# A change to a kernel

A Trainium2 kernel in raw Bass. Each change is traced through the code before it is run; then its result is given, and at the end why.

## The inputs

From the reference program:

~~~python
D_MODEL = 1024
BATCH = 1
SEQ = 512
DEPTH = 2
DEC_BATCH = 8
DEC_SEQ = 1
PAST_LEN = 256
PAGE_SIZE = 128
HEAD_DIM = 64
A_WIDTH = D_MODEL // 2
A_HEADS = A_WIDTH // HEAD_DIM
A_KV_HEADS = A_HEADS // 4
KV_WIDTH = A_KV_HEADS * HEAD_DIM
CMP_BLOCK = 32
CMP_STRIDE = CMP_BLOCK // 2
SEL_BLOCK = 64
SEL_TOP = 16
WINDOW = 512
FORCE_SCORE = 1.0e4
ROT_DIM = HEAD_DIM // 4
ROPE_THETA = 500000.0
B_WIDTH = D_MODEL // 4
CONV_W = 31
C_WIDTH = D_MODEL // 4
C_HEADS = C_WIDTH // HEAD_DIM
LORA_W = 32
LORA_A = 32
LORA_G = 64
RW_SPLITS = (C_WIDTH, C_WIDTH, C_WIDTH, LORA_W, LORA_A, LORA_G)
RW_COLS = sum(RW_SPLITS)
IN_SPLITS = (A_WIDTH,) + (KV_WIDTH,) * 6 + (3 * A_HEADS, B_WIDTH, B_WIDTH, RW_COLS)
IN_COLS = sum(IN_SPLITS)
D_FF = 11 * D_MODEL // 4
RMS_EPS = 1e-6
LN_EPS = 1e-5
GN_EPS = 64e-5
kernel_name = 'nsa_conv_rwkv7_hybrid_step'
~~~

The reference program's inputs, by name, type and shape:

~~~text
x_prompt: float32 [1, 512, 1024]
x_sample: float32 [8, 1, 1024]
cache_cmp_k: float32 [2, 20, 128, 2, 64]
cache_cmp_v: float32 [2, 20, 128, 2, 64]
cache_sel_k: float32 [2, 20, 128, 2, 64]
cache_sel_v: float32 [2, 20, 128, 2, 64]
cache_win_k: float32 [2, 8, 256, 2, 64]
cache_win_v: float32 [2, 8, 256, 2, 64]
state_conv: float32 [2, 8, 30, 256]
state_shift: float32 [2, 8, 896]
state_wkv: float32 [2, 8, 4, 64, 64]
page_table: int32 [8, 2]
w_in: float32 [2, 1024, 2712]
w_out: float32 [2, 1024, 1024]
norms: float32 [2, 6, 1024]
grp_norm: float32 [2, 1024]
ffn_gate: float32 [2, 2, 1024, 2816]
ffn_up: float32 [2, 2, 1024, 2816]
ffn_down: float32 [2, 2, 2816, 1024]
cmp_pe: float32 [2, 2, 32, 64]
cmp_w: float32 [2, 2, 2048, 64]
conv_w: float32 [2, 31, 256]
conv_b: float32 [2, 256]
conv_ln_g: float32 [2, 256]
conv_ln_b: float32 [2, 256]
conv_pw: float32 [2, 256, 256]
conv_pw_b: float32 [2, 256]
rw_mu: float32 [2, 896]
rw_w0: float32 [2, 256]
rw_w2: float32 [2, 32, 256]
rw_a0: float32 [2, 256]
rw_a2: float32 [2, 32, 256]
rw_g2: float32 [2, 64, 256]
rw_kk: float32 [2, 256]
rw_ka: float32 [2, 256]
rw_rk: float32 [2, 4, 64]
rw_ln_w: float32 [2, 256]
rw_ln_b: float32 [2, 256]
~~~

## The kernel

This version passes the check below. Parts that the changes do not touch are left out, as marked.

~~~python
# ... lines 1 to 6 stand in the diff
I32 = mybir.dt.int32
ALU = mybir.AluOpType
ACT = mybir.ActivationFunctionType
X = mybir.AxisListType.X
P = 128
DEPTH, D, SEQ, DEC = 2, 1024, 512, 8
TOK = SEQ + DEC
# ... lines 14 to 16 left out
FC = DFF // P
HD = 64
NQ, NKV = 8, 2
QT = SEQ // P
# ... lines 21 to 86 left out
UK = 8
U_UP = (0, 100)
U_DN = (44, 144)
U_IN, U_OUT, U_END = 68, 90, 168
# ... lines 91 to 97 stand in the diff
    "pool_stage": ("wc_zero", "qz_ready"),
}
SIGNALS = (
    "act_stage act_step ah_ready akv_mm akv_out bonus_in bonus_mm bonus_used cg_sig cmean cmp_out const_in "
    "conv_in conv_state_out conv_state_t croot csq cvar de_ready decayed dm_ready do_ready dp_ready dpt_out "
    "dpt_ready ds_ready dve_stage dve_step dx_mm f_half f_out fa_out fb_mm fb_out fn_ready fq_ready froot fs_done "
    "gD_in gm_ready gmean gr_ready groot gsq gu_used gvar h_ready hh_out hi_ready hq_ready hroot hs_used kd_out "
    "kd_t kkroot kksq kkss kpage_in lo_ready lora_in lora_mm lora_out lora_w_in mat_mm mats_ready mh_ready "
    "ml_ready nat_full0 nat_full1 nat_full2 nat_full3 nm_ready norms_in o_mm o_out o_used odroot om_ready "
    "osq_ready oss_ready ot_ready p_exp p_used page_in pe_in pool_stage pool_step pt_a pt_d pt_ready pv_ready "
    "pw_in pw_ready qr_ready r_ready r_used recip rest_in rope_in rot_ready rot_used rows_st rw_in s_ready sd_in "
# ... lines 109 to 133 stand in the diff
    def up(self, name, k=1):
        self.n[name] = self.n.get(name, 0) + k
        return self.n[name]
    def at(self, name):
        return self.n.get(name, 0)
def trunk(nc, a, o):
    es = ExitStack()
    with es:
# ... lines 142 to 144 left out
        def S(name):
            return sems[name]
        reached = {}
        lay = [0]
        def at(name, n):
            return n + PER[name] * lay[0]
        def stage(name):
            group = next(g for g, names in MILESTONES.items() if name in names)
            return S(group), MILESTONES[group].index(name) + 1 + lay[0] * len(MILESTONES[group])
        def reach(name):
            sem, n = stage(name)
# ... lines 156 to 161 left out
        ps = es.enter_context(nc.psum_tensor("ps", [P, 8, 512], F32))
# ... lines 163 to 181 left out
        big = over("big", at_a, 0, [P, FC * TOK])
        mix = over("mix", at_a, FC * TOK, [P, FC * TOK])
# ... lines 184 to 203 left out
        bones = cst[:, C_BONES:C_BONES + P]
        def halves(v):
            return v.rearrange("p (h n) -> p h n", h=2)
        def pair(b):
            return ps[:, b:b + 2, 0:HALF]
        def chain(eng, name, tally):
            def link(ins):
                ins.then_inc(S(name), 1)
                eng.wait_ge(S(name), at(name, tally.up(name)))
# ... lines 213 to 220 left out
        def mm_tokens(pe, bank, w, x, first, last):
            for h in range(2):
                ins = pe.matmul(ps[:, bank + h, 0:HALF], w, x[:, h * HALF:(h + 1) * HALF], start=first, stop=last)
            return ins
# ... lines 225 to 391 left out
        T_CV, T_CG, T_KC, T_VC, T_GT, T_KS, T_VS, T_KW, T_Q, T_VW, T_RW = 0, 2, 4, 5, 6, 7, 8, 9, 10, 14, 15
        ROW_TILES = (T_KC, T_VC, T_KS, T_VS, T_KW, T_VW)
        NPROJ = 22
# ... lines 395 to 399 left out
        def sp_slot(sp, u, j=None):
# ... lines 401 to 404 left out
        def sp_unit(sp, u, src, nk=UK, j=None):
# ... lines 406 to 517 left out
        def dve_out(dve, e, f, link=None):
# ... lines 519 to 677 left out
        def sp_project(sp, T, l):
# ... lines 679 to 682 left out
            for n in range(2):
                sp.dma_start(cst_in[:, n, :], a["state_conv"][L, 4 * n:4 * n + 4]
                             .rearrange("a b j n -> (a b j) n")).then_inc(S("conv_in"), 16)
# ... lines 686 to 689 left out
            sp.dma_start(rope, a["rope"]).then_inc(S("rope_in"), 16)
            for c in range(6, 9):
                sp_win_unit(sp, l, c)
            sp.wait_ge(S("conv_state_t"), at("conv_state_t", 1))
            sp.dma_start(pw, a["conv_pw"][L].rearrange("a (k p) n -> p (a k) n", p=P)).then_inc(S("pw_in"), 16)
            for c in range(9, NPROJ):
                sp_win_unit(sp, l, c)
            sp.wait_ge(S("unit_done"), at("unit_done", U_IN + NPROJ))
            sp.dma_start(shn, a["state_shift"][L].rearrange("a b n -> (a b) n")).then_inc(S("rw_in"), 16)
            for v in range(2):
                for g in range(2):
                    sp.dma_start(peN[:, v, g * HD:(g + 1) * HD], a["cmp_pe"][L, v].rearrange("a j d -> (a j) d"))\
                        .then_inc(S("pe_in"), 16)
            for name, r0, r1 in (("rw_w2", 0, 32), ("rw_a2", 32, 64), ("rw_g2", 64, 128)):
                sp.dma_start(lora[r0:r1, :], a[name][L].rearrange("a r n -> (a r) n")).then_inc(S("lora_w_in"), 16)
            sp_pages(sp, l, ("cmp_v",), (page_v,), "vpage_in")
        def pe_project(pe, T):
            for c in range(4, NPROJ):
                if c == 5:
                    pe_conv_state_in(pe)
                pe.wait_ge(S("p_used"), at("p_used", c - 1 if c >= 6 else c - 3))
                pe_unit(pe, U_IN + c, 2 * (c % 2), xnH, xnL)
                if c == 17:
                    pe_turn(pe, 0, 1)
                elif c == 19:
                    pe_conv_mean(pe, T)
# ... lines 716 to 726 stand in the diff
            for n in range(2):
                for t in range(2):
                    ins = pe.transpose(ps[:, 4, t * 240 + n * 120:t * 240 + n * 120 + 120],
                                       cst_in[:, n, t * P:(t + 1) * P], ident[0:120, 0:120])
            ins.then_inc(S("conv_state_t"), 1)
        def pe_turn(pe, first, last):
            for n in range(first, last):
                b = 6 if n < 2 else 2 * (n % 2)
                if n == 0:
                    pe.wait_ge(S("p_used"), at("p_used", 10))
# ... lines 737 to 744 stand in the diff
                    .then_inc(S("rot_ready"), 1)
        def pe_rows(pe, first, last):
            for i in range(first, last):
                m = P if i < QT else DEC
                b = 4 + 2 * (i % 2)
                if i == 0:
                    pe.wait_ge(S("p_used"), at("p_used", T_VW + 1))
                    pe.wait_ge(S("qr_ready"), at("qr_ready", 2))
                    pe.wait_ge(S("croot"), at("croot", 1))
                if i >= 2:
                    pe.wait_ge(S("r_used"), at("r_used", 2 * (i - 1)))
                for n in range(6):
                    pe.transpose(ps[0:m, b + n // 4, n % 4 * P:(n % 4 + 1) * P], proj[:, ROW_TILES[n], i * P:i * P + m],
                                 ident)
                pe.transpose(ps[0:m, b + 1, 256:256 + 3 * NQ], proj[0:3 * NQ, T_GT, i * P:i * P + m],
                             ident[0:3 * NQ, 0:3 * NQ]).then_inc(S("r_ready"), 1)
        ROT_TILES = (T_KS, T_KW, T_Q, T_Q + 1, T_Q + 2, T_Q + 3)
        def act_project(act, T, link):
            for c in range(2, NPROJ):
                if c + 2 < NPROJ:
                    act_unit(act, U_IN + c + 2)
                if c == 3:
                    act.wait_ge(S("p_used"), at("p_used", 4))
                    act.activation(sg[:, :, :], proj[:, T_CG:T_CG + 2, :], ACT.Sigmoid).then_inc(S("cg_sig"), 1)
# ... lines 769 to 819 left out
                dve.tensor_tensor(dst, dst, rtq[:, n % 2, :], ALU.add).then_inc(S("qr_ready"), 1)
# ... lines 821 to 827 left out
                pool.tensor_tensor(rtq[:, n % 2, :], proj[:, t, :], rope[:, 0, :], ALU.mult).then_inc(S("x_cos"), 1)
        def sp_rows_out(sp, T, l):
            L = slice(l, l + 1)
            names = ("cmp_k", "cmp_v", "sel_k", "sel_v", "win_k", "win_v")
            sp.wait_ge(S("r_used"), at("r_used", 2 * (QT + 1)))
            for n, name in enumerate(names):
                sp.dma_start(o[f"p_{name}"][L].rearrange("a b (i p) g d -> p (a b i) (g d)", p=P),
                             rows[:, 0:QT, n * P:(n + 1) * P]).then_inc(S("rows_st"), 16)
                if n < 4:
                    dst = o[f"s_{name}"][L].rearrange("a b t g d -> (a b t) (g d)")
                else:
                    dst = o[f"s_{name}"][L, :, PAST - 1].rearrange("a b g d -> (a b) (g d)")
                    src = a[f"cache_{name}"][L, :, 1:PAST].rearrange("a b t g d -> (a b) (t g d)")
                    sp.dma_start(o[f"s_{name}"][L, :, 0:PAST - 1].rearrange("a b t g d -> (a b) (t g d)"), src)\
                        .then_inc(S("rows_st"), 16)
                sp.dma_start(dst, rows[0:DEC, QT, n * P:(n + 1) * P]).then_inc(S("rows_st"), 16)
        def dve_conv_in(dve, T, link):
            dve.wait_ge(S("conv_state_t"), at("conv_state_t", 1))
            dve.tensor_copy(uD[:, :, :, 0:CW - 1].rearrange("p t b j -> p (t b) j"),
                            ps[:, 4, 0:480].rearrange("p (x j) -> p x j", j=CW - 1)).then_inc(S("conv_state_out"), 1)
            link(dve.memset(uP[:, :, 0:CW - 1], 0.0))
            dve.wait_ge(S("cg_sig"), at("cg_sig", 1))
            link(dve.tensor_tensor(uP[:, :, CW - 1:CW - 1 + SEQ], proj[:, T_CV:T_CV + 2, 0:SEQ], sg[:, :, 0:SEQ], ALU.mult))
            dve.tensor_tensor(uD[:, :, :, CW - 1], proj[:, T_CV:T_CV + 2, SEQ:TOK], sg[:, :, SEQ:TOK], ALU.mult)\
                .then_inc(S("u_ready"), 1)
            dve.wait_ge(S("u_ready"), at("u_ready", 1))
            dve.wait_ge(S("conv_state_out"), at("conv_state_out", 1))
        def dve_conv_taps(dve, T, first, last):
            for n in range(first, last):
# ... lines 857 to 859 left out
                if j == 0:
                    dve.tensor_scalar(cT[:, t, 0:SEQ], x, w, vec[:, V_CB + t:V_CB + t + 1], ALU.mult, ALU.add)\
                        .then_inc(S("tap"), 1)
                else:
                    dve.wait_ge(S("tap"), at("tap", n - 1))
                    dve.scalar_tensor_tensor(out=cT[:, t, 0:SEQ], in0=x, scalar=w, in1=cT[:, t, 0:SEQ],
                                             op0=ALU.mult, op1=ALU.add).then_inc(S("tap"), 1)
        def dve_conv_end(dve, T, link):
            dve.wait_ge(S("tap"), at("tap", 2 * CW))
            taps = vec[:, V_CW:V_CW + 2 * CW].rearrange("p (j t) -> p t j", t=2).unsqueeze(2)\
                .broadcast_to((P, 2, DEC, CW))
            for t in range(2):
                link(dve.tensor_tensor(dtmp[:, t], uD[:, t], taps[:, t], ALU.mult))
                link(dve.tensor_reduce(cT[:, t, SEQ:TOK], dtmp[:, t], X, ALU.add))
                link(dve.tensor_scalar(cT[:, t, SEQ:TOK], cT[:, t, SEQ:TOK], vec[:, V_CB + t:V_CB + t + 1], None,
                                       ALU.add))
            dve.sem_inc(reach("conv_ready"), 1)
# ... lines 877 to 883 stand in the diff
            for t in range(7):
                pe.transpose(ps[0:DEC + 1, 7 if t < 4 else 0, (t % 4) * P:(t % 4 + 1) * P],
                             proj[:, T_RW + t, SEQ - 1:TOK], ident)
            pe.wait_ge(S("pe_in"), at("pe_in", 64))
            for v in range(2):
                pe.transpose(ps[:, 0, 384 + v * CB:384 + (v + 1) * CB], peN[:, v, :], ident[0:CB, 0:CB])
            pe.wait_ge(S("rw_in"), at("rw_in", 16))
# ... lines 891 to 893 left out
            ins.then_inc(S("state_t"), 1)
        def act_conv_state(act, T, link):
            act.wait_ge(S("state_t"), at("state_t", 1))
# ... lines 897 to 902 left out
            act.sem_inc(reach("state_rows"), 1)
        def sp_state_out(sp, T, l):
            L = slice(l, l + 1)
            sp.wait_ge(*stage("state_rows"))
            for dst, src in ((o["p_conv"][L].rearrange("a b j n -> (a b j) n"), cout[0:CW - 1, 0:256]),
# ... lines 908 to 912 left out
                sp.dma_start(dst, src).then_inc(S("state_st"), 16)
        def dve_conv_centre(dve, T, link):
            dve.wait_ge(S("cmean"), at("cmean", 1))
# ... lines 916 to 919 left out
            dve.sem_inc(reach("c_centered"), 1)
        def dve_conv_scale(dve, T, link):
# ... lines 922 to 927 left out
            dve.sem_inc(reach("c_scaled"), 1)
        def dve_conv_bias(dve, T, link):
            dve.wait_ge(S("pw_ready"), at("pw_ready", 1))
            for t in range(2):
                ins = dve.tensor_scalar(halves(cT[:, t, :]), pair(4 - 2 * t), vec[:, V_PWB + t:V_PWB + t + 1], None,
                                        ALU.add)
            link(ins)
            dve.sem_inc(reach("ob_ready"), 1)
        def dve_conv_merge(dve, T, link):
            dve.wait_ge(S("croot"), at("croot", 2))
# ... lines 938 to 943 left out
            dve.sem_inc(reach("conv_done"), 1)
        def act_conv_square(act, T, link):
            act.wait_ge(*stage("c_centered"))
            link(act.activation(sg[:, :, :], cT[:, :, :], ACT.Square))
            act.sem_inc(S("csq"), 1)
        def act_conv_root(act, T):
            act.wait_ge(S("cvar"), at("cvar", 1))
            act.activation(halves(cr[:, :]), pair(4), ACT.Sqrt, scale=1 / 256,
                           bias=cst[:, C_EPS + 1:C_EPS + 2]).then_inc(S("croot"), 1)
        def act_conv_silu(act, T, link):
            act.wait_ge(*stage("c_scaled"))
            for t in range(2):
                ins = act.activation(sg[:, t, :], cT[:, t, :], ACT.Silu, bias=vec[:, V_CLB + t:V_CLB + t + 1])
            link(ins)
            act.sem_inc(reach("c_act"), 1)
        def act_conv_sum(act, T, link):
# ... lines 960 to 965 stand in the diff
        def pe_conv_mean(pe, T):
            pe.wait_ge(*stage("conv_ready"))
            pe.wait_ge(S("conv_state_out"), at("conv_state_out", 1))
            for t in range(2):
                ins = mm_tokens(pe, 4, ones, cT[:, t, :], t == 0, t == 1)
            ins.then_inc(S("cmean"), 1)
        def pe_conv_var(pe, T):
            pe.wait_ge(S("csq"), at("csq", 1))
            for t in range(2):
                ins = mm_tokens(pe, 4, ones, sg[:, t, :], t == 0, t == 1)
            ins.then_inc(S("cvar"), 1)
        def pe_conv_pw(pe, T):
            pe.wait_ge(S("pw_in"), at("pw_in", 16))
            pe.wait_ge(*stage("c_act"))
            pe.wait_ge(S("r_used"), at("r_used", 2 * (QT + 1)))
            pe.wait_ge(S("rot_used"), at("rot_used", 6))
            for m in range(2):
                for t in range(2):
                    ins = mm_tokens(pe, 4 - 2 * m, pw[:, t, m * P:(m + 1) * P], sg[:, t, :], t == 0, t == 1)
            ins.then_inc(S("pw_ready"), 1)
        def pe_conv_sum(pe, T):
            pe.wait_ge(S("csq"), at("csq", 2))
            for t in range(2):
                ins = mm_tokens(pe, 2, ones, sg[:, t, :], t == 0, t == 1)
            ins.then_inc(S("cvar"), 1)
# ... lines 991 to 1031 left out
        def sp_compress_w(sp, T, l, v):
# ... lines 1033 to 1036 left out
            for g in range(2):
                sp.dma_start(wc[g * HD:(g + 1) * HD, :, g * HD:(g + 1) * HD], a["cmp_w"][slice(l, l + 1), v]
                             .rearrange("a (j d) e -> d (a j) e", d=HD)).then_inc(S("wc_in"), 16)
        def pool_compress_zero(pool, T, link):
            pool.wait_ge(S("unit_done"), at("unit_done", U_IN))
            link(pool.memset(big[:, 0:CB * P], 0.0))
            pool.sem_inc(reach("wc_zero"), 1)
        def by_phase(v):
            return v.rearrange("p (n s) -> p s n", s=CS)
        def pool_compress(pool, T, link):
            pool.wait_ge(S("unit_done"), at("unit_done", U_IN + NPROJ))
            for v in range(2):
                if v:
                    pool.wait_ge(S("win_ready"), at("win_ready", v))
                pool.tensor_copy(xc[:, :, 0:SEQ // CS], by_phase(proj[:, T_KC + v, 0:SEQ])).then_inc(S("xc_p"), 1)
                if v == 0:
                    pool.wait_ge(*stage("state_rows"))
                pool.tensor_copy(xc[:, :, XCOLS // CS:NB], by_phase(peT[:, v, :])).then_inc(S("xc_p"), 1)
        XB = (0, 1, 6, 7)
        def pe_compress_t(pe, T, v):
            if v == 0:
                pe.wait_ge(S("kpage_in"), at("kpage_in", DEC * NPAGE * 16))
                pe.wait_ge(*stage("state_rows"))
                pe.wait_ge(S("rot_used"), at("rot_used", 6))
            else:
                pe.wait_ge(S("vpage_in"), at("vpage_in", DEC * NPAGE * 16))
                pe.wait_ge(S("xc_a"), at("xc_a", 1))
                pe.wait_ge(S("xc_d"), at("xc_d", 1))
            for x in range(DEC * NPAGE):
                ins = pe.transpose(ps[:, XB[x // 4], x % 4 * P:(x % 4 + 1) * P], (page_k, page_v)[v][:, x, :], ident)
            ins.then_inc(S("xc_t"), 1)
        def pe_compress(pe, T, v):
            pe.wait_ge(S("wc_in"), at("wc_in", 32 * (v + 1)))
            pe.wait_ge(*stage("ob_ready"))
# ... lines 1071 to 1076 stand in the diff
            ins.then_inc(S("win_ready"), 1)
        def act_compress(act, T, link, v):
            act.wait_ge(S("xc_t"), at("xc_t", v + 1))
            if v:
                act.wait_ge(S("win_ready"), at("win_ready", v))
            for x in range(2):
                ins = act.activation(xc[:, :, 32 * (x + 1):32 * (x + 2)], by_phase(ps[:, x, :]), ACT.Copy)
            ins.then_inc(S("xc_a"), 1)
        def dve_compress_in(dve, T, v):
            dve.wait_ge(S("xc_t"), at("xc_t", v + 1))
            if v:
                dve.wait_ge(S("win_ready"), at("win_ready", v))
            for x in range(2):
                ins = dve.tensor_copy(xc[:, :, 32 * (x + 3):32 * (x + 4)], by_phase(ps[:, 6 + x, :]))
            ins.then_inc(S("xc_d"), 1)
        def dve_compress(dve, T, link, v):
            dve.wait_ge(S("win_ready"), at("win_ready", v + 1))
            link(dve.tensor_copy(cbias[:, v:v + 1], ps[:, 4 + v, NWIN - 1:NWIN]))
            link(dve.tensor_scalar((kcmp, vcmp)[v], ps[:, 4 + v, 0:NWIN], cbias[:, v:v + 1], None, ALU.add))
            dve.sem_inc(S("cmp_out"), 1)
        VB = (4, 5, 0)
        def pe_cmp_rows(pe, T):
            pe.wait_ge(S("cmp_out"), at("cmp_out", 2))
# ... lines 1100 to 1104 left out
            ins.then_inc(S("vc_t"), 1)
        def dve_cmp_rows(dve, T, link):
            dve.wait_ge(S("vc_t"), at("vc_t", 1))
# ... lines 1108 to 1111 left out
            dve.sem_inc(reach("vc_ready"), 1)
            dve.wait_ge(*stage("gates_ready"))
        def act_gates(act, T, link):
            act.wait_ge(S("r_used"), at("r_used", 2 * (QT + 1)))
            act.activation(gates[:, 0:QT, :], rows[:, 0:QT, 768:792], ACT.Sigmoid)
            link(act.activation(gates[0:DEC, QT, :], rows[0:DEC, QT, 768:792], ACT.Sigmoid))
            act.sem_inc(reach("gates_ready"), 1)
# ... lines 1119 to 1124 left out
        DONE = [max(n for n, v in enumerate(UNITS) if v[:2] == (k // 3, k % 3)) + 1 for k in range(3 * QT)]
# ... lines 1126 to 1129 left out
        def pe_scores(pe, u):
            i, br, _ = UNITS[u]
            nk = keys_of(i, br)[0]
            q, k = (qT, kcmp) if br == CMPB else (qrT, kT[br - 1])
# ... lines 1134 to 1140 stand in the diff
                                start=True, stop=True)
            ins.then_inc(S("s_ready"), 1)
        def pe_prompt(pe, T):
            pe.wait_ge(*stage("vc_ready"))
            pe.wait_ge(S("qr_ready"), at("qr_ready", 6))
            pe_scores(pe, 0)
            pe_scores(pe, 1)
            for u, (i, br, t0) in enumerate(UNITS):
                nk, nt, kk = keys_of(i, br)
                pe.wait_ge(S("p_exp"), at("p_exp", u + 1))
                if u:
                    pe.wait_ge(S("pt_a"), at("pt_a", u))
                    pe.wait_ge(S("pt_d"), at("pt_d", u))
# ... lines 1154 to 1157 left out
                ins.then_inc(S("pt_ready"), 1)
# ... lines 1159 to 1163 left out
        def pe_values(pe, u):
            i, br, t0 = UNITS[u]
            nk, nt, kk = keys_of(i, br)
            pe.wait_ge(S("pt_a"), at("pt_a", u + 1))
            pe.wait_ge(S("pt_d"), at("pt_d", u + 1))
            k = 3 * i + br
            if t0 == 0 and k >= 2:
                pe.wait_ge(S("o_used"), at("o_used", k - 1))
# ... lines 1172 to 1229 left out
        def dve_combine(dve, T, link, k):
# ... lines 1231 to 1240 left out
            dve.tensor_tensor(dst.rearrange("p (h d) -> p h d", d=HD), src, f, ALU.mult).then_inc(S("o_used"), 1)
            dve.wait_ge(S("o_used"), at("o_used", k + 1))
            if br:
                link(dve.tensor_tensor(oacc[:, i, :], oacc[:, i, :], otmp, ALU.add))
        def dve_prompt(dve, T, link):
            dve_softmax(dve, T, link, 0)
            for u, (i, br, _) in enumerate(UNITS):
# ... lines 1248 to 1250 left out
                dve.wait_ge(S("pt_ready"), at("pt_ready", u + 1))
                if u >= 2:
                    dve.wait_ge(S("pv_ready"), at("pv_ready", u - 1))
                dve.tensor_copy(turned(PT[0:kk, u % 2, 1, :], u), turned(ps[0:kk, 5, :], u)).then_inc(S("pt_d"), 1)
# ... lines 1255 to 1258 left out
            for k in range(3 * QT):
                if DONE[k] > len(UNITS) - 2:
                    dve_combine(dve, T, link, k)
            dve.sem_inc(reach("oacc_ready"), 1)
        def dve_prompt_norm(dve, T, link):
            dve.wait_ge(*stage("oroot"))
            link(dve.reciprocal(osq, osq))
            for i in range(QT):
# ... lines 1267 to 1272 stand in the diff
                    .then_inc(S("om_ready"), 1)
            dve.wait_ge(S("om_ready"), at("om_ready", 4))
        def pe_prompt_out(pe, T):
            pe.wait_ge(*stage("on_ready"))
            for t in range(4):
                if t >= 2:
                    pe.wait_ge(S("om_ready"), at("om_ready", t - 1))
                for i in range(QT):
                    heads = oacc[:, i, t * P:(t + 1) * P]
                    ins = pe.transpose(ps[:, t % 2, i * P:(i + 1) * P], heads, ident)
                ins.then_inc(S("ot_ready"), 1)
        def pool_qz(pool, T, link):
            pool.wait_ge(S("win_ready"), at("win_ready", 2))
            pool.wait_ge(S("qr_ready"), at("qr_ready", 6))
# ... lines 1287 to 1292 left out
            pool.sem_inc(reach("qz_ready"), 1)
        def sp_decode_in(sp, T, l):
            def window(kind, dst):
                for n in range(2):
                    sp.dma_start(dst[:, 8 * n:8 * n + 8], a[f"cache_win_{kind}"][slice(l, l + 1), 4 * n:4 * n + 4]
                                 .rearrange("a b (n t) g d -> t (a b n) (g d)", t=P)).then_inc(S("wwin_in"), 16)
            sp.wait_ge(S("xc_t"), at("xc_t", 2))
            sp_pages(sp, l, ("sel_k",), (kpage,), "skpage_in")
            sp.wait_ge(*stage("gates_ready"))
            sp.dma_start(gD, gates[0:DEC, QT, :]).then_inc(S("gD_in"), 16)
            sp.wait_ge(S("pt_ready"), at("pt_ready", len(UNITS)))
# ... lines 1304 to 1401 left out
            act.sem_inc(S("de_ready"), 1)
        def act_decode(act, T, link):
# ... lines 1404 to 1410 left out
            act.wait_ge(*stage("oD_ready"))
            act.activation(oD2, oD, ACT.Square).then_inc(S("osq_ready"), 1)
            act.wait_ge(S("oss_ready"), at("oss_ready", 1))
            act.activation(small[:, 0:DEC], ps[:, 6, 0:DEC], ACT.Sqrt, scale=1 / 512, bias=cst[:, C_EPS:C_EPS + 1])\
                .then_inc(S("odroot"), 1)
        def dve_decode_max(dve, T, link, br):
            dve.wait_ge(S("ds_ready"), at("ds_ready", br + 1))
# ... lines 1418 to 1423 left out
            dve.sem_inc(S("dm_ready"), 1)
        def dve_decode_weigh(dve, T, link, br):
            nk = PAST + DEC if br else NCMP_D
            if br == 0:
                dve.wait_ge(S("gD_in"), at("gD_in", 16))
            dve.wait_ge(S("de_ready"), at("de_ready", br + 1))
# ... lines 1430 to 1432 left out
            dve.sem_inc(S("dp_ready"), 1)
        def dve_decode_turned(dve, T, link, br):
            dve.wait_ge(S("dpt_ready"), at("dpt_ready", br + 1))
            if br:
                dve.tensor_copy(dPT[:, 0:2, :], ps[:, 3, 0:128].rearrange("p (n m) -> p n m", n=2))
                link(dve.tensor_copy(dPT[0:DEC, 2, :], ps[0:DEC, 3, 128:192]))
            else:
# ... lines 1440 to 1446 stand in the diff
            dve_rw_decode(dve, T, link, 0)
            dve_decode_turned(dve, T, link, 0)
            dve_rw_keys(dve, T, link, 9)
# ... lines 1450 to 1465 left out
            dve.wait_ge(S("do_ready"), at("do_ready", 3))
# ... lines 1467 to 1470 left out
            dve.sem_inc(reach("oD_ready"), 1)
            dve.wait_ge(S("odroot"), at("odroot", 1))
# ... lines 1473 to 1478 left out
            dve.sem_inc(reach("attn_done"), 1)
        rw = proj[:, T_RW:NPROJ, :]
        xm = proj[:, 0:7, :]
        wdec, aa, gate, nkk, bb = (big[:, 6144 + 1040 * n:6144 + 1040 * (n + 1)].rearrange("p (m t) -> p m t", m=2)
                                   for n in range(5))
        tt = wks[:, 6656:7696].rearrange("p (m t) -> p m t", m=2)
# ... lines 1485 to 1498 left out
        tok = mix[:, 7 * TOK:7 * TOK + 3072]
        bst, kst, vst_ = (tok[:, 1024 * n:1024 * (n + 1)].rearrange("p (m c n) -> p m c n", m=2, c=NCH)
                          for n in range(3))
        ag = mid[:, 4 * TOK:4 * TOK + 2048].rearrange("p (m c s n) -> p m c s n", m=2, c=NCH, s=2)
        mats = fT[:, 0:4096].rearrange("p (m k c n) -> p m k c n", m=2, k=4, c=NCH)
        inv = proj[:, T_RW:NPROJ, :].rearrange("p c t -> p (c t)")
# ... lines 1505 to 1511 stand in the diff
        sk = wks[:, 8008:8024]
        pend = wks[:, 8024:8040].rearrange("p (m c) -> p m c", m=2)
        i2 = cst[:, C_I2:C_I2 + HD]
        def levels(n):
            return cst[:, C_LVL + n * HD:C_LVL + (n + 1) * HD]
        def bc4(v, n):
            return v.unsqueeze(1).broadcast_to((P, n, v.shape[1]))
        def sp_rwkv(sp, T, l):
            L = slice(l, l + 1)
            sp.wait_ge(S("rows_st"), at("rows_st", 16 * 14))
            sp.wait_ge(S("state_st"), at("state_st", 16 * 5))
            sp.wait_ge(*stage("sd_new"))
            for m in range(2):
                sp.dma_start(o["s_wkv"][L, :, 2 * m:2 * m + 2].rearrange("a b q v k -> (q v) (a b) k"),
                             sd[:, m * DEC:(m + 1) * DEC, :]).then_inc(S("wkv_st"), 16)
            sp.wait_ge(S("mat_mm"), at("mat_mm", 4))
            sp_wout(sp, l, 0, 2)
            for m in range(2):
                sp.wait_ge(S("swk_ready"), at("swk_ready", m + 1))
                sp.dma_start(o["p_wkv"][L, :, 2 * m:2 * m + 2].rearrange("a b q v k -> v (a b q) k"),
                             swk[:, m].rearrange("p (q k) -> p q k", q=2)).then_inc(S("wkv_st"), 16)
# ... lines 1533 to 1539 stand in the diff
                if x >= 2:
                    pe.wait_ge(S("lora_out"), at("lora_out", x - 1))
                for h in range(2):
                    ins = pe.matmul(ps[:, 2 + 4 * (x % 2) + h, 0:HALF], lora[r0:r1, m * P:(m + 1) * P],
                                    xm[r0:r1, 6, h * HALF:(h + 1) * HALF], start=True, stop=True)
                ins.then_inc(S("lora_mm"), 1)
# ... lines 1546 to 1558 stand in the diff
                m = x // 3
                act.wait_ge(S("lora_mm"), at("lora_mm", x + 1))
                dst = halves((wdec, aa, gate)[x % 3][:, m, :])
                src = pair(2 + 4 * (x % 2))
                if x % 3 == 2:
                    act.activation(dst, src, ACT.Copy).then_inc(S("lora_out"), 1)
# ... lines 1565 to 1576 stand in the diff
        def dve_shift(dve, T, link, tiles):
            t = slice(*tiles)
            dve.tensor_tensor(xm[:, t, 1:SEQ], rw[:, t, 0:SEQ - 1], rw[:, t, 1:SEQ], ALU.subtract)
            dve.tensor_scalar(xm[:, t, 0], rw[:, t, 0], -1.0, None, ALU.mult)
            link(dve.tensor_tensor(xm[:, t, SEQ:TOK], shT[:, t], rw[:, t, SEQ:TOK], ALU.subtract))
            for c in range(*tiles):
                ins = dve.scalar_tensor_tensor(out=xm[:, c, :], in0=xm[:, c, :], scalar=vec[:, V_MU + c:V_MU + c + 1],
                                               in1=rw[:, c, :], op0=ALU.mult, op1=ALU.add)
            link(ins)
# ... lines 1586 to 1592 stand in the diff
            link(ins)
            dve.sem_inc(reach("kk_raw"), 1)
        RW_KEY_UNIT, RW_KEY_PARTS = 4, 8
        def dve_rw_keys(dve, T, link, part):
            if part == 0:
                dve.wait_ge(S("lora_out"), at("lora_out", 6))
# ... lines 1599 to 1604 left out
            elif part < 6:
                if part == 2:
                    dve.wait_ge(S("kkroot"), at("kkroot", 2))
# ... lines 1608 to 1612 left out
            elif part == 7:
                link(dve.scalar_tensor_tensor(out=bb, in0=nkk, scalar=-1.0, in1=aa, op0=ALU.mult, op1=ALU.mult))
                dve.wait_ge(*stage("w_ready"))
            elif part < 10:
                m = part - 8
                for c in range(NCH):
                    s = slice(c * CH, (c + 1) * CH)
                    ins = dve.tensor_tensor_scan(pp[:, m, s], wdec[:, m, s], wdec[:, m, s], 1.0, ALU.mult, ALU.bypass)
                link(ins)
                dve.tensor_copy(pend[:, m], pp[:, m, 0:SEQ].rearrange("p (c t) -> p c t", t=CH)[:, :, CH - 1])
            else:
                m, h = (part - 10) // 2, slice(part % 2 * SEQ // 2, (part % 2 + 1) * SEQ // 2)
# ... lines 1625 to 1642 stand in the diff
            if n == 0:
                dve.wait_ge(S("sd_in"), at("sd_in", 32))
                link(dve.tensor_tensor(zt, sd, z, ALU.mult))
                link(dve.tensor_reduce(sk, zt, X, ALU.add))
                dve.wait_ge(*stage("w_ready"))
# ... lines 1648 to 1652 left out
            elif n == 3:
                for m in range(2):
                    ins = dve.tensor_tensor(zt[:, m * DEC:(m + 1) * DEC], z[:, m * DEC:(m + 1) * DEC],
                                            xm[:, 4 + m, SEQ:TOK].unsqueeze(2).broadcast_to((P, DEC, HD)), ALU.mult)
                link(ins)
                link(dve.tensor_tensor(sd, sd, zt, ALU.add))
                dve.sem_inc(reach("sd_new"), 1)
            else:
                link(dve.tensor_tensor(zt, sd, z, ALU.mult))
# ... lines 1662 to 1668 stand in the diff
                def ch(v):
                    return v[:, m, 0:SEQ].rearrange("p (c t) -> p c t", t=CH)
                dve.tensor_tensor(ar[:, m, :, 1, :], ch(xm[:, 0:2, :]), pc[:, m], ALU.mult)
                dve.tensor_tensor(ar[:, m, :, 0, 1:CH], ch(nkk)[:, :, 1:CH], pc[:, m, :, 0:CH - 1], ALU.mult)
                dve.tensor_copy(ar[:, m, :, 0, 0], ch(nkk)[:, :, 0])
                link(dve.tensor_tensor(bt[:, m], ch(bb), ch(tt), ALU.mult))
                link(dve.tensor_tensor(kt[:, m], ch(xm[:, 2:4, :]), ch(tt), ALU.mult))
                e = pend[:, m].unsqueeze(2).broadcast_to((P, NCH, CH))
                link(dve.tensor_tensor(bh[:, m], bt[:, m], e, ALU.mult))
                link(dve.tensor_tensor(kh[:, m], kt[:, m], e, ALU.mult))
                dve.sem_inc(S("decayed"), 1)
# ... lines 1680 to 1682 left out
        def pe_rw_chunks(pe, T):
            for m in range(2):
                pe.wait_ge(S("decayed"), at("decayed", m + 1))
                srcs = (bh[:, m], kh[:, m], xm[:, 4 + m, 0:SEQ].rearrange("p (c t) -> p c t", t=CH), ar[:, m, :, 0, :])
                for n, v in enumerate(srcs):
                    if m:
                        pe.wait_ge(S("stack_out"), at("stack_out", n + 1))
# ... lines 1690 to 1692 left out
                    ins.then_inc(S("stack_t"), 1)
                for n, v in enumerate((bt, kt)):
                    if m:
                        pe.wait_ge(S("mats_ready"), at("mats_ready", n + 1))
# ... lines 1697 to 1831 left out
                        dve.tensor_tensor(xi[:, m], yy[:, m], bc4(i2, NCH), ALU.add).then_inc(S("x_ready"), 1)
# ... lines 1833 to 1842 left out
                    dve.tensor_tensor(xT[:, m], xT[:, m], dxT, ALU.add).then_inc(S("x_ready"), 1)
# ... lines 1844 to 1890 left out
            act.sem_inc(S("gsq"), 1)
# ... lines 1892 to 1897 left out
            act.sem_inc(S("groot"), 1)
# ... lines 1899 to 1905 left out
            act.sem_inc(S("gsq"), 1)
# ... lines 1907 to 2003 left out
                tile(m, 0).then_inc(S("fb_mm"), 1)
            tile(6, 1).then_inc(S("fb_mm"), 1)
            pe_out_sums(pe, e, 0)
            tile(7, 1).then_inc(S("unit_done"), 1)
# ... lines 2008 to 2021 left out
        def act_wout(act, e):
            act_unit(act, U_OUT + 6, KE)
            act_wout_early(act, 3)
            act.wait_ge(*stage("merged_ready"))
# ... lines 2026 to 2029 left out
            for m in range(full(e)):
# ... lines 2031 to 2035 left out
                act.activation(sq[:, m % 2, :], f_v[:, m, :], ACT.Square).then_inc(S("fq_ready"), 1)
            act_end(act, e)
        def dve_wout(dve, e):
# ... lines 2039 to 2047 left out
                    dve_unit(dve, U_UP[1] + 1)
            dve_add_square(dve, e, full(e) - 1)
            for h in range(2):
                for m in (6, 7):
# ... lines 2052 to 2060 stand in the diff
            sp_wout(sp, l, 2, KC + 2)
        def pe_mixer(pe, T):
# ... lines 2063 to 2074 stand in the diff
            pe_rw_out(pe, T)
        def act_mixer(act, T, link):
            act_project(act, T, link)
            act_conv_state(act, T, link)
# ... lines 2079 to 2084 stand in the diff
            act_prompt(act, T, link)
            act_decode(act, T, link)
            act_rw_chunks(act, T, link)
            act_rw_out(act, T, link)
# ... lines 2089 to 2105 stand in the diff
            dve_decode(dve, T, link)
            dve_rw_decay(dve, T, link)
            dve_rw_chunks(dve, T, link)
            dve_rw_out(dve, T, link)
        def pool_mixer(pool, T, l, link):
            pool_compress_zero(pool, T, link)
# ... lines 2112 to 2117 stand in the diff
            sp_first(sp)
            for l in layers(T):
                sp_ffn(sp, l, 0)
                sp_mixer(sp, T, l)
# ... lines 2122 to 2200 left out
~~~

## The check

Each version is built for the chip and then run in the instruction-level simulator with its race detector on. The run must end, and the outputs must be finite and agree with the reference within bounds. A version can fail by a data race, a semaphore race, a deadlock, NaN or inf, wrong values, a read of memory that it has not written, or a refusal by the build. The simulator fills memory that was never written with NaN and refuses most reads of bytes that still belong to an earlier tile.

## Change 1, to the kernel above

~~~diff
--- before.py
+++ after.py
@@ -1,6 +1,7 @@
 from contextlib import ExitStack
 import concourse.bass as bass
 from concourse import mybir
+import collections
 import numpy as np
 F32 = mybir.dt.float32
 F32R = mybir.dt.float32r
@@ -91,7 +92,7 @@
 KE = 6
 DN_K = ((0, 8), (8, 8), (16, 6))
 MILESTONES = {
-    "dve_stage": ("conv_ready", "c_centered", "c_scaled", "ob_ready", "lora_in", "conv_done", "kk_raw",
+    "dve_stage": ("conv_ready", "c_centered", "c_scaled", "ob_ready", "lora_in", "kk_raw", "conv_done",
                   "vc_ready", "oacc_ready", "on_ready", "sd_new", "oD_ready", "attn_done",
                   "bonus_in", "g_centered", "oc_ready", "merged_ready"),
     "act_stage": ("c_act", "state_rows", "lora_act", "gates_ready", "w_ready", "oroot"),
@@ -109,25 +110,9 @@
     "sg_ready skpage_in sq_added st_mm st_ready stack_out stack_t state_st state_t svpage_in swk_ready swk_t tap "
     "trans_mm u_ready unit_done ur_ready vc_t vec_in vec_t vn_ready vn_t vpage_in wc_in win_ready wkv_st wu_mm "
     "wu_out wu_out_d wwin_in x_cos x_dec_out x_in x_ready x_rows_out x_t xc_a xc_d xc_p xc_t xh_ready xl_ready "
-    "y_masked y_mm y_out y_st y_t z_ready zb_ready "
+    "y_masked y_mm y_out y_st y_t z_ready z_used zb_ready "
 ).split()
-PER = {
-    "act_step": 18, "akv_mm": 2, "akv_out": 2, "bonus_mm": 1, "bonus_used": 1, "cg_sig": 1, "cmean": 1, "cmp_out": 2,
-    "conv_in": 32, "conv_state_out": 1, "conv_state_t": 1, "croot": 2, "csq": 2, "cvar": 2, "de_ready": 3,
-    "decayed": 2, "dm_ready": 3, "do_ready": 3, "dp_ready": 3, "dpt_out": 3, "dpt_ready": 3, "ds_ready": 3,
-    "dve_step": 226, "dx_mm": 10, "fa_out": 8, "fb_mm": 8, "gD_in": 16, "gmean": 1, "groot": 2, "gsq": 2, "gvar": 2,
-    "hh_out": 2, "kd_out": 8, "kd_t": 8, "kkroot": 2, "kksq": 2, "kkss": 2, "kpage_in": 256, "lora_mm": 6,
-    "lora_out": 6, "lora_w_in": 48, "mat_mm": 4, "mats_ready": 4, "mh_ready": 8, "ml_ready": 8, "nm_ready": 26,
-    "o_mm": 2, "o_out": 2, "o_used": 12, "odroot": 1, "om_ready": 4, "osq_ready": 1, "oss_ready": 1, "ot_ready": 4,
-    "p_exp": 26, "p_used": 22, "pe_in": 64, "pool_step": 6, "pt_a": 26, "pt_d": 26, "pt_ready": 26, "pv_ready": 26,
-    "pw_in": 16, "pw_ready": 1, "qr_ready": 6, "r_ready": 5, "r_used": 10, "rope_in": 16, "rot_ready": 6,
-    "rot_used": 6, "rows_st": 224, "rw_in": 16, "s_ready": 26, "sd_in": 32, "skpage_in": 256, "st_mm": 14,
-    "st_ready": 16, "stack_out": 8, "stack_t": 8, "state_st": 80, "state_t": 1, "svpage_in": 256, "swk_ready": 2,
-    "swk_t": 2, "tap": 62, "trans_mm": 2, "u_ready": 1, "unit_done": 168, "vc_t": 1, "vec_in": 256, "vec_t": 1,
-    "vpage_in": 256, "wc_in": 64, "win_ready": 2, "wkv_st": 64, "wu_mm": 2, "wu_out": 1, "wu_out_d": 1, "wwin_in": 64,
-    "x_cos": 6, "x_ready": 12, "xc_a": 2, "xc_d": 2, "xc_p": 4, "xc_t": 2, "y_masked": 12, "y_mm": 12, "z_ready": 5,
-    "zb_ready": 5,
-}
+PER = collections.defaultdict(int)
 class Tally:
     def __init__(self):
         self.n = {}
@@ -716,11 +701,16 @@
                     pe_turn(pe, 1, 2)
                 elif c == 20:
                     pe_conv_var(pe, T)
-            pe_rows(pe, 0, QT + 1)
+            pe_turn(pe, 2, 3)
+            pe_rows(pe, 0, 2)
+            pe_turn(pe, 3, 4)
+            pe_rows(pe, 2, 4)
+            pe_turn(pe, 4, 5)
+            pe_rows(pe, 4, QT + 1)
+            pe_turn(pe, 5, 6)
             pe_conv_state(pe, T)
-            pe_turn(pe, 2, 6)
+            pe_conv_pw(pe, T)
             pe_compress_t(pe, T, 0)
-            pe_conv_pw(pe, T)
         def pe_conv_state_in(pe):
             pe.wait_ge(S("conv_in"), at("conv_in", 32))
             pe.wait_ge(S("p_used"), at("p_used", 3))
@@ -737,8 +727,9 @@
                 if n == 1:
                     pe.wait_ge(S("rot_used"), at("rot_used", 1))
                 if n == 2:
+                    pe.wait_ge(S("p_used"), at("p_used", NPROJ - 1))
+                if n == 3:
                     pe.wait_ge(S("p_used"), at("p_used", NPROJ))
-                    pe.wait_ge(*stage("state_rows"))
                 if n >= 4:
                     pe.wait_ge(S("rot_used"), at("rot_used", n - 1))
                 mm_tokens(pe, b, cst[:, C_ROT:C_ROT + P], proj[:, ROT_TILES[n], :], True, True)\
@@ -877,7 +868,7 @@
         def pe_conv_state(pe, T):
             pe.wait_ge(S("u_ready"), at("u_ready", 1))
             pe.wait_ge(S("r_used"), at("r_used", 2 * (QT + 1)))
-            pe.wait_ge(S("p_used"), at("p_used", NPROJ))
+            pe.wait_ge(S("rot_used"), at("rot_used", 5))
             for t in range(2):
                 pe.transpose(ps[0:CW - 1, 6, t * P:(t + 1) * P], uP[:, t, SEQ:SEQ + CW - 1], ident)
                 ins = pe.transpose(ps[0:DEC, 6, 256 + t * P:256 + (t + 1) * P], uD[:, t, :, CW - 1], ident)
@@ -960,6 +951,7 @@
             act.wait_ge(*stage("ob_ready"))
             link(act.activation(sg[:, :, :], cT[:, :, :], ACT.Square))
             act.sem_inc(S("csq"), 1)
+        def act_conv_sum_root(act, T, link):
             act.wait_ge(S("cvar"), at("cvar", 2))
             act.activation(halves(cr[:, :]), pair(2), ACT.Sqrt, scale=1 / 256,
                            bias=cst[:, C_EPS:C_EPS + 1]).then_inc(S("croot"), 1)
@@ -1071,6 +1063,8 @@
             pe.wait_ge(S("xc_p"), at("xc_p", 2 * (v + 1)))
             pe.wait_ge(S("xc_a"), at("xc_a", v + 1))
             pe.wait_ge(S("xc_d"), at("xc_d", v + 1))
+            if v:
+                pe.wait_ge(S("kkroot"), at("kkroot", 1))
             for j in range(CB):
                 ins = pe.matmul(ps[:, 4 + v, 0:NWIN], wc[:, j, :], xc[:, j % CS, j // CS:j // CS + NWIN],
                                 start=j == 0, stop=j == CB - 1)
@@ -1134,7 +1128,7 @@
             if u >= 2:
                 pe.wait_ge(S("p_exp"), at("p_exp", u - 1))
             if u == 1:
-                pe.wait_ge(S("kkroot"), at("kkroot", 2))
+                pe.wait_ge(S("lora_out"), at("lora_out", 6))
             for t, g, c in heads_of(u):
                 h = slice(g * HD, (g + 1) * HD)
                 ins = pe.matmul(ps[:, 2 * (u % 2) + g, c:c + nk], q[h, t, i * P:(i + 1) * P], k[h, 0:nk],
@@ -1267,6 +1261,7 @@
                 link(dve.tensor_scalar(oacc[:, i, :], oacc[:, i, :], osq[:, i:i + 1], None, ALU.mult))
             dve.sem_inc(reach("on_ready"), 1)
         def dve_prompt_out(dve, T, link):
+            dve.wait_ge(S("state_st"), at("state_st", 5 * 16))
             for t in range(4):
                 dve.wait_ge(S("ot_ready"), at("ot_ready", t + 1))
                 dve.tensor_scalar(merged[:, t, 0:SEQ], ps[:, t % 2, :], vec[:, V_GRP + t:V_GRP + t + 1], None, ALU.mult)\
@@ -1440,7 +1435,6 @@
                 link(dve.tensor_copy(dPT[0:NCMP_D, 0, :], ps[0:NCMP_D, 3, 0:64]))
             dve.sem_inc(S("dpt_out"), 1)
         def dve_decode(dve, T, link):
-            dve_rw_spread(dve, T, link, 0)
             dve_decode_max(dve, T, link, 0)
             dve_rw_keys(dve, T, link, 8)
             dve_decode_weigh(dve, T, link, 0)
@@ -1505,7 +1499,8 @@
         xi, xT, yy = (inv[:, 1024 * n:1024 * (n + 1)].rearrange("p (m c n) -> p m c n", m=2, c=NCH) for n in range(3))
         oT = mid[:, 0:2 * TOK].rearrange("p (m t) -> p m t", m=2)
         sd = mid[:, 2 * TOK:2 * TOK + 1024].rearrange("p (x k) -> p x k", k=HD)
-        zz = big[:, 2048:3072].rearrange("p (x k) -> p x k", k=HD)
+        zz = [v.rearrange("p (x k) -> p x k", k=HD)
+              for v in (big[:, 2048:3072], mix[:, T_RW * TOK + 2048:T_RW * TOK + 3072])]
         zt = big[:, 3072:4096].rearrange("p (x k) -> p x k", k=HD)
         shn = wks[0:DEC, 6656:6656 + RWC]
         shT = wks[:, 7952:8008].rearrange("p (c b) -> p c b", c=7)
@@ -1533,7 +1528,7 @@
         def pe_lora(pe, T, first, last):
             pe.wait_ge(S("lora_w_in"), at("lora_w_in", 3 * 16))
             pe.wait_ge(*stage("lora_act"))
-            pe.wait_ge(S("croot"), at("croot", 2))
+            pe.wait_ge(S("kkroot"), at("kkroot", 2))
             pe.wait_ge(S("xc_d"), at("xc_d", 2))
             for x in range(first, last):
                 m, (r0, r1) = x // 3, ((0, 32), (32, 64), (64, 128))[x % 3]
@@ -1546,13 +1541,24 @@
         def pe_kk_norm(pe, T):
             for m in range(2):
                 pe.wait_ge(S("kksq"), at("kksq", m + 1))
-                pe.wait_ge(S("lora_out"), at("lora_out", 5 + m))
-                mm_tokens(pe, 2 + 4 * m, bones, tt[:, m, :], True, True).then_inc(S("kkss"), 1)
+                if m == 0:
+                    pe.wait_ge(S("cmp_out"), at("cmp_out", 1))
+                else:
+                    pe.wait_ge(S("croot"), at("croot", 2))
+                mm_tokens(pe, 4 - 2 * m, bones, tt[:, m, :], True, True).then_inc(S("kkss"), 1)
         def act_lora_in(act, T, link):
             act.wait_ge(*stage("lora_in"))
             act.activation(xm[0:32, 6, :], xm[0:32, 6, :], ACT.Tanh)
             link(act.activation(xm[64:128, 6, :], xm[64:128, 6, :], ACT.Sigmoid))
             act.sem_inc(reach("lora_act"), 1)
+        def act_kk_square(act, T, link):
+            act.wait_ge(*stage("kk_raw"))
+            for m in range(2):
+                act.activation(tt[:, m, :], nkk[:, m, :], ACT.Square).then_inc(S("kksq"), 1)
+        def act_kk_root(act, T, link):
+            for m in range(2):
+                act.wait_ge(S("kkss"), at("kkss", m + 1))
+                act.activation(halves(tt[:, m, :]), pair(4 - 2 * m), ACT.Sqrt).then_inc(S("kkroot"), 1)
         def act_lora(act, T, link):
             act.wait_ge(*stage("conv_done"))
             for x in range(6):
@@ -1565,12 +1571,6 @@
                 else:
                     bias = (V_W0, V_A0)[x % 3] + m
                     act.activation(dst, src, ACT.Sigmoid, bias=vec[:, bias:bias + 1]).then_inc(S("lora_out"), 1)
-            act.wait_ge(*stage("kk_raw"))
-            for m in range(2):
-                act.activation(tt[:, m, :], nkk[:, m, :], ACT.Square).then_inc(S("kksq"), 1)
-            for m in range(2):
-                act.wait_ge(S("kkss"), at("kkss", m + 1))
-                act.activation(halves(tt[:, m, :]), pair(2 + 4 * m), ACT.Sqrt).then_inc(S("kkroot"), 1)
             act.wait_ge(S("lora_out"), at("lora_out", 6))
             link(act.activation(wdec, wdec, ACT.Exp, scale=-float(np.exp(-0.5))))
             act.sem_inc(reach("w_ready"), 1)
@@ -1586,7 +1586,6 @@
         def dve_shift_state(dve, T, link):
             dve.wait_ge(*stage("state_rows"))
         def dve_kk(dve, T, link):
-            dve.wait_ge(S("state_st"), at("state_st", 5 * 16))
             for m in range(2):
                 ins = dve.tensor_scalar(nkk[:, m, :], xm[:, 2 + m, :], vec[:, V_KK + m:V_KK + m + 1], -1.0,
                                         ALU.mult, ALU.mult)
@@ -1625,18 +1624,28 @@
                 link(dve.reciprocal(tt[:, m, h], pp[:, m, h]))
         def pe_rw_decode(pe, T, n):
             pe.wait_ge(S("z_ready"), at("z_ready", n + 1))
+            if n:
+                pe.wait_ge(S("z_used"), at("z_used", n))
+            else:
+                pe.wait_ge(*stage("oacc_ready"))
+            z = zz[n % 2]
             for h in range(2):
-                ins = pe.matmul(ps[:, 4 + h, :], bones, zz[:, 8 * h:8 * h + 8, :].rearrange("p x k -> p (x k)"),
+                ins = pe.matmul(ps[:, 4 + h, :], bones, z[:, 8 * h:8 * h + 8, :].rearrange("p x k -> p (x k)"),
                                 start=True, stop=True)
             ins.then_inc(S("zb_ready"), 1)
-        def dve_rw_spread(dve, T, link, n):
-            v = (nkk, wdec, bb, xm[:, 2:4, :], xm[:, 0:2, :])[n][:, :, SEQ:TOK]
-            for m in range(2):
-                ins = dve.tensor_tensor(zz[:, m * DEC:(m + 1) * DEC, :],
-                                        v[:, m].unsqueeze(2).broadcast_to((P, DEC, HD)),
-                                        i2.unsqueeze(1).broadcast_to((P, DEC, HD)), ALU.mult)
-            link(ins)
-            dve.sem_inc(S("z_ready"), 1)
+        def pool_rw_spread(pool, T, link):
+            pool.wait_ge(*stage("oacc_ready"))
+            pool.wait_ge(*stage("w_ready"))
+            for n, x in enumerate((nkk, wdec, bb, xm[:, 2:4, :], xm[:, 0:2, :])):
+                v = x[:, :, SEQ:TOK]
+                if n >= 2:
+                    pool.wait_ge(S("zb_ready"), at("zb_ready", n - 1))
+                for m in range(2):
+                    ins = pool.tensor_tensor(zz[n % 2][:, m * DEC:(m + 1) * DEC, :],
+                                             v[:, m].unsqueeze(2).broadcast_to((P, DEC, HD)),
+                                             i2.unsqueeze(1).broadcast_to((P, DEC, HD)), ALU.mult)
+                link(ins)
+                pool.sem_inc(S("z_ready"), 1)
         def dve_rw_decode(dve, T, link, n):
             dve.wait_ge(S("zb_ready"), at("zb_ready", n + 1))
             z = ps[:, 4:6, :].rearrange("p h (x k) -> p (h x) k", k=HD)
@@ -1662,7 +1671,7 @@
                 for m in range(2):
                     link(dve.tensor_reduce(oT[:, m, SEQ:TOK], zt[:, m * DEC:(m + 1) * DEC], X, ALU.add))
             if n < 4:
-                dve_rw_spread(dve, T, link, n + 1)
+                dve.sem_inc(S("z_used"), 1)
         def dve_rw_decay(dve, T, link):
             pc = pp[:, :, 0:SEQ].rearrange("p m (c t) -> p m c t", t=CH)
             for m in range(2):
@@ -2052,9 +2061,9 @@
                     dve_wout_add(dve, e, m, h)
         def sp_mixer(sp, T, l):
             sp_project(sp, T, l)
-            sp_rows_out(sp, T, l)
             sp_compress_w(sp, T, l, 1)
             sp_state_out(sp, T, l)
+            sp_rows_out(sp, T, l)
             sp_decode_in(sp, T, l)
             sp_rwkv(sp, T, l)
             sp.wait_ge(S("o_mm"), at("o_mm", 2))
@@ -2063,12 +2072,12 @@
             pe_project(pe, T)
             pe_compress(pe, T, 0)
             pe_conv_sum(pe, T)
+            pe_kk_norm(pe, T)
             pe_compress_t(pe, T, 1)
             pe_lora(pe, T, 0, 2)
             pe_compress(pe, T, 1)
             pe_lora(pe, T, 2, 6)
             pe_cmp_rows(pe, T)
-            pe_kk_norm(pe, T)
             pe_prompt(pe, T)
             pe_decode(pe, T)
             pe_rw_chunks(pe, T)
@@ -2079,6 +2088,9 @@
             act_compress(act, T, link, 0)
             act_conv_sum(act, T, link)
             act_lora_in(act, T, link)
+            act_kk_square(act, T, link)
+            act_conv_sum_root(act, T, link)
+            act_kk_root(act, T, link)
             act_compress(act, T, link, 1)
             act_gates(act, T, link)
             act_lora(act, T, link)
@@ -2089,17 +2101,17 @@
         def dve_mixer(dve, T, link):
             dve_project(dve, T, link)
             dve_shift_state(dve, T, link)
+            dve_conv_bias(dve, T, link)
             dve_compress_in(dve, T, 0)
-            dve_conv_bias(dve, T, link)
             dve_shift(dve, T, link, (6, 7))
             dve.sem_inc(reach("lora_in"), 1)
             dve_shift(dve, T, link, (0, 4))
+            dve_kk(dve, T, link)
             dve_compress(dve, T, link, 0)
+            dve.wait_ge(S("xc_p"), at("xc_p", 4))
+            dve_shift(dve, T, link, (4, 6))
             dve_compress_in(dve, T, 1)
             dve_conv_merge(dve, T, link)
-            dve_kk(dve, T, link)
-            dve.wait_ge(S("xc_p"), at("xc_p", 4))
-            dve_shift(dve, T, link, (4, 6))
             dve_compress(dve, T, link, 1)
             dve_cmp_rows(dve, T, link)
             dve_prompt(dve, T, link)
@@ -2112,6 +2124,7 @@
             pool_rope(pool, T, link)
             pool_compress(pool, T, link)
             pool_qz(pool, T, link)
+            pool_rw_spread(pool, T, link)
         @block.sync
         def _(sp):
             T = Tally()
~~~

### Trace

1. The diff in order.
 - Header: adds `import collections`. Milestones: `kk_raw` goes before `conv_done`. Signals: `z_used` is added. `PER` becomes `collections.defaultdict(int)`, and its whole table is removed.
 - `pe_project`: turns 2 to 5 interleave with `pe_rows`; `pe_conv_pw` moves before `pe_compress_t`.
 - `pe_turn`: `p_used` waits replace the `state_rows` wait. `pe_conv_state`: `rot_used` 5 replaces `p_used`, bank 0.
 - `act_conv_sum` is split into two. `pe_compress` with v=1 gains a `kkroot` 1 wait, bank 5. `pe_scores` waits `lora_out` 6.
 - `dve_prompt_out` gains the `state_st` wait, and `dve_kk` loses it.
 - `zz` becomes two buffers; the spread moves from Vector to Pool; `pe_rw_decode` waits `z_used`.
 - `pe_kk_norm` moves to banks 4-5 and 2-3; `pe_lora` waits `kkroot` 2; `act_kk_square` and `act_kk_root` are split off.
 - The mixers are reordered for SP, PE, ACT, DVE and Pool.

2. The milestone swap. `stage(name)` takes the index in the tuple, so `reach` must be called in tuple order. The new DVE order is `dve_conv_bias` (`ob_ready`), `lora_in`, `dve_kk` (`kk_raw`), then `dve_conv_merge` (`conv_done`), then `vc_ready`. The tuple reads `ob_ready, lora_in, kk_raw, conv_done, vc_ready`. The two agree.

3. Is there a cycle around the new normalisation? PE runs compress 0, conv sum, kk norm, then compress_t 1. For m=0 the norm waits `kksq` 1 and `cmp_out` 1. ACT gives `kksq` after `kk_raw`, before any root. DVE gives `kk_raw` before `dve_compress(…, 0)`, which needs `win_ready` 1 from compress 0, earlier on PE. For m=1 the norm waits `croot` 2. That comes from `act_conv_sum_root`, which needs `cvar` 2, from `pe_conv_sum`, earlier on PE. DVE waits `xc_p` 4, which Pool reaches after `win_ready` 1. No cycle appears.

4. Do the new banks overlap live data? `pair(4)` is banks 4 and 5. Bank 4 holds compress 0 until `cmp_out` 1, which the norm waits for. Bank 5 next takes compress 1, now behind `kkroot` 1, the ACT read of that pair. `pair(2)` holds the conv sum until the ACT root that raises `croot` 2. The lora products in bank 2 wait `kkroot` 2. Within one layer these accesses are ordered.

5. The Pool spread. Its operands are SBUF views (`nkk`, `wdec`, `bb`, `xm`, `i2`), legal for Pool, which cannot reach PSUM. The second `zz` ends at 15*520+3072 = 10872 in `mix`, which has 22*520 = 11440 columns. For n=0 and 1 no `zb_ready` wait is made, since the two buffers are fresh; for n=2 the wait is `zb_ready` 1, the PE read of `zz[0]`; for n=4 it is `zb_ready` 3. PE for n waits `z_used` n, so banks 4 and 5 are rewritten only after DVE has finished with product n-1. DVE raises it for n=0 to 3, that is four times per layer. One question remains for `bb`: Pool waits `w_ready`, while `bb` is written in DVE keys part 7. The function says `elif part == 7`, with `RW_KEY_UNIT, RW_KEY_PARTS = 4, 8`, so parts 0 to 7 plausibly run inside `dve_prompt`, and `oacc_ready` follows them. The deciding lines, 1255 to 1258, are left out, so this stays there.

6. The `PER` table. What does a wait value become on the second layer? The lines are `return n + PER[name] * lay[0]` and `DEPTH, D, SEQ, DEC = 2, 1024, 512, 8`. The trunk runs `for l in layers(T)`, so there are two layers. In the old code layer 1 gives `at("conv_in", 32)` = 32 + 32*1 = 64. With an empty `defaultdict(int)`, `PER["conv_in"]` is 0, so layer 1 gives 32 + 0*1 = 32. No added line of the diff stores into `PER`, and `Tally.up` writes only `self.n`. In unchanged printed code `PER` is only read, in `at`. A static table had no need of a filling pass, and DMA semaphores such as `conv_in` are passed as literal counts, with no tally to fill from.

7. Do semaphores restart between layers, which would make 0 right? `stage` keeps `lay[0] * len(MILESTONES[group])`, so milestone semaphores still grow across layers, and the old table existed to add the per-layer amounts. Nothing printed clears a semaphore.

8. The first trips in layer 1. SP issues two DMAs: `sp.dma_start(cst_in[:, n, :], …).then_inc(S("conv_in"), 16)`. Layer 0 left `conv_in` at 32. PE does `pe.wait_ge(S("conv_in"), at("conv_in", 32))`, which passes at once. It then reads `cst_in[:, n, t * P:(t + 1) * P]` by transpose. The Trainium skill's DMA page says only the full increment means the data has landed; the increment of this layer's DMA is never waited for here. Could another wait cover it? The next one, `p_used` 3, is also stale: it stands at 22 from layer 0. No printed wait on that path names the layer 1 load.

9. A same-engine case. `link` does `eng.wait_ge(S(name), at(name, tally.up(name)))`. The old per-layer figure for `dve_step` was 226, so layer 1 waits for 1 to 226 are met by layer 0's increments alone. `dve_compress` writes `cbias[:, v:v + 1]`, links, and reads it as a pointer scalar in the next `tensor_scalar`. The Trainium skill's VectorE page says that a `[P,1]` scalar written by the instruction in front is read stale without a semaphore. So the chain no longer orders these two.

10. A PSUM case. In layer 1 `pe_compress` waits `xc_p`, `xc_a`, `xc_d` at layer 0 values, and `dve_compress` waits `win_ready` 1 or 2, standing at 2 already. DVE may read bank 4 while PE still accumulates there. The Trainium skill's PSUM page states that two engines on one bank and quadrant are a collision. The wait values of layer 0 itself, with `lay[0]` = 0, are unaffected.

11. Could it stop instead? Lower wait values only pass earlier, so the missing offsets add no deadlock. Wrong or NaN values can follow from stale reads, but the race detector would see the unordered pair first. Whether the unchanged hidden part asserts on `PER` cannot be known from the printed lines. A semaphore race is conceivable, as old increments meet new waits, but the unordered memory accesses are many and certain.

12. Weighing. The reordering and the Pool spread hold where they can be followed. The emptied `PER` strips the layer offset from every layer 1 wait whose count comes from `at`, so the loads, chains and PSUM reads that rest on such waits lose that ordering on every schedule. The expected failure is a data race.

Verdict before the run: it fails with a data race (chance of passing: 6 in 100).

### Result

The version failed with a data race.

~~~text
RaceCondition: Single-core race (core 0)
WRITE(big_62) without proper synchronization with prior op READ(big_62) which is DVE instruction #632, but this WRITE is only synchronized with DVE instructions through #628.
Prior Instruction I-19830 : DVE TensorTensor wait:S[dve_step]>=162 out=[dt.float32@mid_52_set+1040:[[4160, 128], [1, 1024]]] in=[dt.float32@mid_52_set+1040:[[4160, 128], [1, 1024]], dt.float32@big_62_set+3072:[[11440, 128], [1, 1024]]] op=AluOpType.add  update:S[dve_step]++1
Current Instruction I-22316 :  PL Memset wait:S[unit_done]>=68 out=[dt.float32@big_62_set:[[11440, 128], [1, 4096]]] mode=Const constant=0  update:S[pool_step]++1
~~~

## Trying a fix

Steps 6 and 7 found it. The Pool memset of `big` waits `unit_done` 68 where layer 1 needs 68 + 168 = 236, so DVE #632 is uncovered beyond #628. The table must return with `dve_step` 226 - 5 = 221, `pool_step` 6 + 5 = 11, and `z_used` 4.

~~~diff
--- before.py
+++ after.py
@@ -113,5 +113,21 @@
     "y_masked y_mm y_out y_st y_t z_ready z_used zb_ready "
 ).split()
-PER = collections.defaultdict(int)
+PER = {
+    "act_step": 18, "akv_mm": 2, "akv_out": 2, "bonus_mm": 1, "bonus_used": 1, "cg_sig": 1, "cmean": 1, "cmp_out": 2,
+    "conv_in": 32, "conv_state_out": 1, "conv_state_t": 1, "croot": 2, "csq": 2, "cvar": 2, "de_ready": 3,
+    "decayed": 2, "dm_ready": 3, "do_ready": 3, "dp_ready": 3, "dpt_out": 3, "dpt_ready": 3, "ds_ready": 3,
+    "dve_step": 221, "dx_mm": 10, "fa_out": 8, "fb_mm": 8, "gD_in": 16, "gmean": 1, "groot": 2, "gsq": 2, "gvar": 2,
+    "hh_out": 2, "kd_out": 8, "kd_t": 8, "kkroot": 2, "kksq": 2, "kkss": 2, "kpage_in": 256, "lora_mm": 6,
+    "lora_out": 6, "lora_w_in": 48, "mat_mm": 4, "mats_ready": 4, "mh_ready": 8, "ml_ready": 8, "nm_ready": 26,
+    "o_mm": 2, "o_out": 2, "o_used": 12, "odroot": 1, "om_ready": 4, "osq_ready": 1, "oss_ready": 1, "ot_ready": 4,
+    "p_exp": 26, "p_used": 22, "pe_in": 64, "pool_step": 11, "pt_a": 26, "pt_d": 26, "pt_ready": 26, "pv_ready": 26,
+    "pw_in": 16, "pw_ready": 1, "qr_ready": 6, "r_ready": 5, "r_used": 10, "rope_in": 16, "rot_ready": 6,
+    "rot_used": 6, "rows_st": 224, "rw_in": 16, "s_ready": 26, "sd_in": 32, "skpage_in": 256, "st_mm": 14,
+    "st_ready": 16, "stack_out": 8, "stack_t": 8, "state_st": 80, "state_t": 1, "svpage_in": 256, "swk_ready": 2,
+    "swk_t": 2, "tap": 62, "trans_mm": 2, "u_ready": 1, "unit_done": 168, "vc_t": 1, "vec_in": 256, "vec_t": 1,
+    "vpage_in": 256, "wc_in": 64, "win_ready": 2, "wkv_st": 64, "wu_mm": 2, "wu_out": 1, "wu_out_d": 1, "wwin_in": 64,
+    "x_cos": 6, "x_ready": 12, "xc_a": 2, "xc_d": 2, "xc_p": 4, "xc_t": 2, "y_masked": 12, "y_mm": 12, "z_ready": 5,
+    "z_used": 4, "zb_ready": 5,
+}
 class Tally:
     def __init__(self):
~~~

With the offsets back, the layer 1 memset waits `unit_done` 236, and loads, chains and PSUM reads wait for their own layer. The new risk is a count: a `dve_step` or `pool_step` total that is too high stalls layer 1, and one too low leaves a race. Five spreads with one `link` each moved, which fixes both sums. The new bank order or the second `zz` buffer may still hide a fault in left-out lines, but a pass is likelier. Chance of passing: 82 in 100.

The patched version passed the check.

The run confirms that the layer offsets and the three new counts suffice in the simulator; the patched version was not run on a chip. It tested the 221, 11 and 4 together, so none is proven alone. The patch cures the fault and adds no order beyond what the per-layer waits need. It gives up the empty `defaultdict` and keeps the change's reordering and the Pool spread. `import collections` is left without a printed use.

## Why change 1 failed

The rule comes from the code: `at` returns `n + PER[name] * lay[0]`, and the semaphores keep growing from layer to layer. With an empty table, a layer 1 wait whose count comes from `at` is met by layer 0's increments and orders nothing new; waits from `stage` keep their offset. Before the change, `"unit_done": 168` protected the memset, whose own lines did not change.

A chip would be exposed as well (not run): the Trainium skill's architecture page says engines synchronise only through semaphores and calls unsynced access to the same memory a real hazard.

The trace in hindsight. The forecast before the first run was right. Step 6 decided it, by finding that with the empty table "layer 1 gives 32 + 0*1 = 32".

Step 9 is false in "layer 1 waits for 1 to 226". Five spread links left DVE, so layer 0 makes 221 `dve_step` increments.

Step 3 is false in "before any root". `pe_rows` waits `croot` 1, and `pe_conv_pw`, which `ob_ready` needs, comes after it, so `act_conv_root` precedes `kksq`.

The pairs of steps 8 to 10 are not the one reported, and no run showed them as failures. The patched version restores the offsets of their waits.

Step 1 is false on Pool's mixer: it is not reordered and only gains `pool_rw_spread`.

Step 5 rested on left-out lines for `bb`. Its "the two buffers are fresh" holds only in that no spread of the layer has filled them: the first, `big[:, 2048:3072]`, lies in the 4096 columns that the Pool memset writes. Between that earlier use and the first spread stand the memset's own `link`, Pool's wait for `win_ready` 2 in `pool_qz` and the wait for `oacc_ready`. The patched version's pass found no fault in either point in the simulator. Step 6 could show only in printed code that nothing fills `PER`; the message bears this out for `unit_done`.

To carry over. When a change replaces a table of per-layer semaphore totals, compute one second-layer wait by hand. When links move between engines, recount each engine's total, as with `dve_step` 226 to 221 and `pool_step` 6 to 11.
